# A change to a kernel

A Trainium2 kernel in raw Bass. Each change is traced through the code before it is run; then its result is given, and at the end why.

## The inputs

From the reference program:

~~~python
D_MODEL = 1024
BATCH = 1
SEQ = 1024
DEPTH = 1
DEC_BATCH = 8
DEC_SEQ = 4
PAST_LEN = 512
PAGE_SIZE = 128
MIX_WIDTH = D_MODEL
GDN_WIDTH = MIX_WIDTH // 2
GDN_HEADS = 4
GDN_DK = GDN_WIDTH // GDN_HEADS
GDN_DV = GDN_WIDTH // GDN_HEADS
GDN_CONV = 4
GDN_CHUNK = 64
DIFF_WIDTH = MIX_WIDTH - GDN_WIDTH
DIFF_HEADS = 4
DIFF_DV = DIFF_WIDTH // DIFF_HEADS
DIFF_DQK = DIFF_DV // 2
Q_BLOCK = 128
D_FF = 2816
FFN_CONV = 3
EPS = 1e-6
COL_GDN_Z = 3 * GDN_WIDTH
COL_GDN_B = 4 * GDN_WIDTH
COL_GDN_A = COL_GDN_B + GDN_HEADS
COL_DIFF = COL_GDN_A + GDN_HEADS
IN_COLS = COL_DIFF + 3 * DIFF_WIDTH
kernel_name = 'hybrid_gdn_diffattn_step'
~~~

The reference program's inputs, by name, type and shape:

~~~text
x_prompt: float32 [1, 1024, 1024]
x_sample: float32 [8, 4, 1024]
state_gdn_conv: float32 [1, 8, 3, 1536]
state_gdn_S: float32 [1, 8, 4, 128, 128]
cache_k: float32 [1, 40, 128, 4, 128]
cache_v: float32 [1, 40, 128, 4, 128]
page_table: int32 [8, 4]
state_ffn_conv: float32 [1, 8, 2, 5632]
attn_norm_g: float32 [1, 1024]
w_in: float32 [1, 1024, 3592]
gdn_conv_w: float32 [1, 4, 1536]
gdn_A_log: float32 [1, 4]
gdn_dt_bias: float32 [1, 4]
gdn_out_norm_g: float32 [1, 128]
diff_q_norm_g: float32 [1, 64]
diff_k_norm_g: float32 [1, 64]
diff_lambda_q1: float32 [1, 64]
diff_lambda_k1: float32 [1, 64]
diff_lambda_q2: float32 [1, 64]
diff_lambda_k2: float32 [1, 64]
diff_subln_g: float32 [1, 128]
w_out: float32 [1, 1024, 1024]
ffn_norm_g: float32 [1, 1024]
w_up: float32 [1, 1024, 5632]
ffn_conv_w: float32 [1, 3, 5632]
ffn_conv_b: float32 [1, 5632]
w_down: float32 [1, 2816, 1024]
~~~

## The kernel

This version passes the check below. Parts that the changes do not touch are left out, as marked.

~~~python
import math
from contextlib import ExitStack
import concourse.bass as bass
from concourse import mybir
F32 = mybir.dt.float32
F32R = mybir.dt.float32r
BF16 = mybir.dt.bfloat16
I32 = mybir.dt.int32
ALU = mybir.AluOpType
ACT = mybir.ActivationFunctionType
AX = mybir.AxisListType
P = 128
D = 1024
KT = D // P
# ... lines 15 to 18 left out
T = SEQ + NS
# ... lines 20 to 40 left out
G_PAD, F_PAD = CG - 1, CF - 1
# ... lines 42 to 141 left out
def norm_and_projection(nc, i, o, c, feat, ba, x_hi, x_lo, x_scratch, z_scratch, z_out, sem):
# ... lines 143 to 272 left out
    with nc.Block() as block:
# ... lines 274 to 391 left out
        def _(act):
# ... lines 393 to 397 left out
            def root_of(t):
# ... lines 399 to 403 left out
                nc.scalar.activation(rms[0:n, t:t + 1], square_sum[0:n, t:t + 1], ACT.Sqrt, bias=c["eps"][0:n, 0:1], scale=1.0
                                     ).then_inc(rooted, 1)
            def diagonal(t):
# ... lines 407 to 410 left out
                nc.scalar.activation(diag[t % 2][0:n, 0:n], c["ident"][0:n, 0:n], ACT.Copy, scale=rstd[0:n, t:t + 1]
                                     ).then_inc(diag_made, 1)
            def x_high(t):
                n = rows_of(t)
                act.wait_ge(valued, t + 1)
                nc.scalar.copy(x_hi[:, :, tokens(t)], value[t % 2][:, :, 0:n]).then_inc(x_hi_done, 1)
# ... lines 417 to 429 left out
            for t in range(2, NT + 1):
                root_of(t)
                diagonal(t - 1)
                x_high(t - 2)
# ... lines 434 to 436 left out
            x_high(NT - 1)
            x_high(NT)
# ... lines 439 to 443 left out
            def drain_gdn(n, s):
# ... lines 445 to 452 left out
                nc.scalar.activation(acc[s][:, 0:G_OUT], pre[s][:, 0:G_OUT], ACT.Copy,
                                     scale=c["gcol"][:, bass.ds(n, 1), NB * G_PAD:NB * G_PAD + 1].rearrange("p o r -> p (o r)")
# ... lines 455 to 471 left out
            def square_root(j):
# ... lines 473 to 476 left out
                nc.scalar.activation(root[j % 2][:, :], small[:, bank("job", j), 0:TG], ACT.Sqrt, bias=head_eps[:, e:e + 1], scale=1.0
# ... lines 478 to 484 left out
            def gate_functions():
# ... lines 486 to 491 left out
                nc.scalar.activation(a_neg[:, :, :], a_neg[:, :, :], ACT.Ln, bias=c["ones"][:, 0:1], scale=1.0).then_inc(gate_act, 1)
# ... lines 493 to 531 left out
        def _(dve):
# ... lines 533 to 563 left out
            for j, scale in enumerate((DH ** 0.5, (1.0 - LAM_INIT) * DH ** 0.5, 1.0, HALF ** 0.5)):
                nc.vector.tensor_scalar(c["gain"][:, j:j + 1], psum[0][:, 0, 2 * KT + j:2 * KT + j + 1], scale, None,
# ... lines 566 to 582 left out
            for j in range(2):
                nc.vector.tensor_tensor_reduce(out=lam_prod[:, j, :], in0=lam[:, 2 * j, :], in1=lam[:, 2 * j + 1, :], scale=1.0,
# ... lines 585 to 843 left out
def delta_and_attention(nc, i, o, c, feat, ba, key_in, at_scratch, dd_scratch, z_out, S_out, sem):
    m = Memory(nc, c["free"], c["limit"])
    W4 = [P, H, P]
    NE = 2
# ... lines 848 to 883 left out
    cut = sem("c_cut")
# ... lines 885 to 955 left out
    with nc.Block() as block:
# ... lines 957 to 1049 left out
        def _(pe):
# ... lines 1051 to 1112 left out
            def join(n, level):
# ... lines 1114 to 1125 left out
                for h in range(H):
                    for rows in blocks_of(level):
                        one, two = first_half(rows), second_half(rows)
                        if level == 0:
                            mm = nc.tensor.matmul(chain[0][rows, cols(h, 16)], AT_off[rows, h, rows], D(n)[rows, h, one],
                                                  start=True, stop=True)
                        else:
                            mm = nc.tensor.matmul(chain[0][two, cols(h, 16 << level)], AT[n % 2][one, h, two], D(n)[one, h, one],
# ... lines 1134 to 1291 left out
        def _(act):
# ... lines 1293 to 1304 left out
            def exps(a, x):
                n = (units[a][1] + 1) * P
                act.wait_ge(maxed, 2 * a + x + 1)
                nc.scalar.activation(e[a % NE][x][:, 0:n], score[x][:, 0:n], ACT.Exp, bias=nmax[:, a % NE, x:x + 1],
                                     scale=1.0, accum_out=total[:, a % NE, x:x + 1]).then_inc(expd, 1)
# ... lines 1310 to 1492 left out
def sample_stage(nc, i, o, c, feat, ba, key_in, z_scratch, S_out, o_hi, o_lo, sem):
# ... lines 1494 to 1620 left out
    with nc.Block() as block:
# ... lines 1622 to 1940 left out
        def _(act):
# ... lines 1942 to 1956 left out
            def exps(t):
                act.wait_ge(maxed, t + 1)
                nc.scalar.activation(e[t][:, 0:PAST], score[t][:, :], ACT.Exp, bias=stat[t][:, 2:3], scale=1.0,
                                     accum_out=stat[t][:, 3:4])
                nc.scalar.activation(e[t][:, PAST:PAST + NS], fresh[t][:, :], ACT.Exp, bias=stat[t][:, 2:3], scale=1.0,
# ... lines 1962 to 1965 left out
            def root(g):
# ... lines 1967 to 1969 left out
                nc.scalar.activation(roots[:, 0:width(g)], total(g)[:, 0:width(g)], ACT.Sqrt, bias=o_eps[:, :], scale=1.0
# ... lines 1971 to 2023 left out
            nc.scalar.activation(o_root[:, :], o_sq[:, :], ACT.Sqrt, bias=o_eps[:, :], scale=1.0).then_inc(act_done, 1)
# ... lines 2025 to 2027 left out
            def root_few(t):
                act.wait_ge(few_summed, t + 1)
                nc.scalar.activation(roots_few[t][:, :, :], key_ps[t][:, 0:H * SB * NL].rearrange("p (h n) -> p h n", h=H), ACT.Sqrt,
                                     bias=o_eps[:, :], scale=1.0).then_inc(few_rooted, 1)
# ... lines 2032 to 2043 left out
        def _(dve):
# ... lines 2045 to 2078 left out
            def delta_by_token():
# ... lines 2080 to 2082 left out
                for out, x, scale in ((kbg, 0, nbeg[:, :]), (kdec, 0, dec[:, :]), (vb, 1, gb[:, 1:2])):
                    nc.vector.tensor_scalar(out[:, :], bank_b[:, x * DH:(x + 1) * DH], scale, None, ALU.mult).then_inc(dve_done, 1)
# ... lines 2085 to 2216 left out
                    add_state(6)
                    add_state(7)
                    keep_map(0)
            maxes(1)
            weigh(1)
            keep_map(1)
            add_rows(0)
            delta_norm()
            dve.wait_ge(w_high, 1)
            nc.vector.tensor_tensor(c["w_lo"][0][:, :, :], c["w_raw"][0][:, :, :], r32(c["w_hi"][0][:, :, :]), ALU.subtract)
            delta_gate()
            norm_few(0)
            dve.wait_ge(head_high, 1)
            nc.vector.tensor_tensor(o_lo[:, 0, :], head_out[0], r32(o_hi[:, 0, :]), ALU.subtract)
            add_rows(1)
            norm_few(1)
    m.free()
def output_and_mlp(nc, i, o, c, feat, o_hi, o_lo, o_at, feat_at, w_at, h_scratch, g_scratch, x_scratch, sem):
    m = Memory(nc, c["free"])
    hT = feat[:, H:3 * H, :]
    head_out = [feat[:, t if t < H else 2 * H + t, :] for t in range(2 * H)]
    raw, w_hi, w_lo = c["w_raw"], c["w_hi"], c["w_lo"]
    NRW = NB * F_PAD + CF + 1
    Q = 11
    NO = 2 * KT
    HK, HB = KT // 2, T // 2
    HQ = HB // 2
    PROMPT2 = SEQ - HB
    NP = 7
    WR = 5
    TB = 88
    NTB = HB // TB
    OPB = 4 * HK * HB * 2
    def operand(name, at, n, width, parts):
        return tuple(m.at(f"{name}_{x}", [P, parts, width], F32R, at + (x == "lo") * n) for x in ("hi", "lo"))
    h_at = feat_at + 4 * H * T
    g2_at = h_at + 4 * KT * T + 96
    X_AT = {"P6": feat_at, "P1": g2_at, "P2": g2_at + OPB, "P5": o_at, "P7": o_at + OPB, "P4": o_at + 2 * OPB, "P3": o_at + 3 * OPB}
    xop = {n: operand(f"m_x{n}", at, OPB // 2, HB, HK) for n, at in X_AT.items()}
    t1 = m.at("m_t1", [P, HK, HB], F32, X_AT["P5"] + OPB // 2)
    root = m.at("m_root", [TB, 2 * NTB], F32, feat_at - 2656)
    up_raw = m.at("up_raw", [P, 2, KT, P], F32, w_at)
    sums = m.at("up_sums", [P, 4, HK, P], F32, w_at + 8192)
    W_AT = [w_at + 28672, w_at + 32768, w_at + 36864, w_at + 16384, w_at + 20480]
    wop = [operand(f"up_w{s}", at, 2048, P, HK) for s, at in enumerate(W_AT)]
    rows = m.at("f_rows", [NRW, Q * P], F32, w_at + 32768)
    col = m.at("f_col", [P, 2 * FT, NRW], F32, w_at + 40960)
    total = m.at("h_total", [P, T], F32, w_at + 44480)
    tail = m.at("f_tail", [P, 2 * FT, F_TAIL], F32, w_at + 44480)
    end_at = w_at + 49152
    u1, u2, u3 = (m.at(f"up_u{x}", [P, HB], F32, end_at + 4 * HB * x) for x in range(3))
    square = m.at("h_square", [P, HB], F32, end_at)
    diag = m.at("h_diag", [TB, NTB, TB], F32, end_at + 4 * HB * 2)
    acc = [m.at(f"f_acc{s}", [P, F_BUF], F32, h_at + 4320 * s) for s in range(2)]
    prod = m.at("f_prod", [P, T], F32, h_at + 8640)
    pre = [m.at("f_pre0", [P, F_BUF], F32, h_at + 7 * 4 * T), m.at("f_pre1", [P, F_BUF], F32, h_at + 7 * 4 * T - 4320)]
    tail_tok = m.at("f_tail_tok", [F_TAIL, 2, 4 * P], F32, h_at + 7 * 4 * T - 4320 - 4096)
    pair = [m.ps(f"f_pair{b}", [P, 2, 512]) for b in range(4)]
    bank = [pair[b // 2][:, b % 2, :] for b in range(8)]
    PX, PY, PZ, PW = (pair[b][:, :, 0:HQ] for b in range(4))
    OF = {"P1": 0, "P2": 0, "P6": 1, "P7": 1, "P4": 1, "P5": 2, "P3": 2}
# ... lines 2278 to 2284 stand in the diff
        return NP * p + order(p).index(name)
    def quad(rows_, cols_):
        return up_raw[:, rows_, cols_ * HK:(cols_ + 1) * HK, :]
    A11, A12, A21, A22 = quad(0, 0), quad(0, 1), quad(1, 0), quad(1, 1)
    S1, S2, S3, S4 = (sums[:, s, :, :] for s in range(4))
    W_OF = {"P1": A11, "P2": A12, "P3": S4, "P4": A22, "P5": S1, "P6": S2, "P7": S3}
    S_NTH = {"P7": 1, "P6": 2, "P5": 3, "P3": 4}
    one, two = slice(0, HB), slice(HB, T)
    halves = (one, two)
    def by_bank(ap):
        return ap.rearrange("p (x t) -> p x t", x=2)
    RES, RINGW, NRAW, NGOP, NGRAW = 8, 6, 3, 9, 3
    SLOT_OF = ["P1", "P6", "P2", "P7", "P5", "P4", "P3"]
    dw = [operand(f"dn_w{s}", X_AT[SLOT_OF[s // 2]] + 8192 * (s % 2), 4096, D, 1) for s in range(RES + RINGW)]
    w_in = [m.at(f"dn_raw{s}", [P, D], F32, at) for s, at in enumerate((w_at + 24576, w_at, w_at + 4096))]
    G_AT = [w_at + 8192, w_at + 20480] + [w_at + 28672 + 2816 * s for s in range(4)] + [w_at + 40960, end_at, end_at + 2816]
    dg = [operand(f"dn_g{s}", at, 1408, TG, 1) for s, at in enumerate(G_AT)]
    g_in = [m.at(f"dn_g_in{s}", [P, TG], F32, w_at + 11008 + 1408 * s) for s in range(NGRAW)]
    C = m.at("dn_C", [P, KT, T], F32, h_at)
    y_rows = [m.at(f"y_rows{x}", [P, 4, P], F32, X_AT["P4"] + 2048 * x) for x in range(16)]
    few_rows = [m.at(f"y_few{x}", [NS, 4 * P], F32, X_AT["P5"] + 2048 * x) for x in range(2)]
    tail_last = m.at("f_tail_last", [F_TAIL, 2, 2 * P], F32, X_AT["P5"] + 4096)
    STREAM = list(range(RES, FT))
    KS = [list(range(FT)), list(range(4)) + STREAM + list(range(4, RES)), STREAM + list(range(RES))]
    STEPS = [(g, k) for g in range(NG) for k in KS[g]]
    WLOADS = [u for u, (g, k) in enumerate(STEPS) if g == 0 or k >= RES]
    NTH_W = {u: x for x, u in enumerate(WLOADS)}
    STREAMED = [u for u, (g, k) in enumerate(STEPS) if k >= RES]
    NTH_S = {u: x for x, u in enumerate(STREAMED)}
    TAIL = len(STEPS) - RES
    def w_slot(u):
        g, k = STEPS[u]
        return k if k < RES else RES + NTH_S[u] % RINGW
    w_o = i["w_out"][0].rearrange("(k p) n -> p k n", p=P)
    w_u = i["w_up"][0].rearrange("(k p) n -> p k n", p=P)
    w_d = i["w_down"][0]
    loaded = [sem(f"w_loaded{s}") for s in range(2)]
    split_hi, split_lo = sem("w_split_hi"), sem("w_split_lo")
    unit_done, unit_kept = sem("unit_done"), sem("unit_kept")
    x_in = [sem("x_in_first"), sem("x_in_rest")]
    o_hi_done, o_lo_done = sem("w_o_hi_done"), sem("w_o_lo_done")
    h_out = [sem(f"h_out{u}") for u in range(NO)]
    squared, gathered, scaled_h = sem("hn_squared"), sem("hn_gathered"), sem("hn_scaled")
    t1_made, t3_made, t2_made, t4_made = (sem(f"m_{x}_made") for x in ("t1", "t3", "t2", "t4"))
    x_hi_done, x_lo_done = ({n: sem(f"m_x{n}_{x}_done") for n in ORDER} for x in ("hi", "lo"))
    totalled, rooted, inverted, diag_made, spread = (sem(f"hn_{x}") for x in ("totalled", "rooted", "inverted", "diag_made", "spread"))
    rows_in, rows_turned, rows_kept = sem("f_rows_in"), sem("f_rows_turned"), sem("f_rows_kept")
    up_in = [sem(f"up_in_{n}") for n in ("gate", "value")]
    sums_made, up_hi, up_lo, multiplied = sem("up_sums_made"), sem("up_hi"), sem("up_lo"), sem("up_multiplied")
    u1_kept, kept_11, kept = sem("up_u1_kept"), sem("up_kept_11"), sem("up_kept")
    pads, state_put, tail_kept = sem("f_pads"), sem("f_state_put"), sem("f_tail_kept")
    tap0, tap1, taps, activated, gated = (sem(f"f_{x}") for x in ("tap0", "tap1", "taps", "activated", "gated"))
    g_out = sem("g_out")
    tail_turned, tail_rows, tail_out = sem("f_tail_turned"), sem("f_tail_rows"), sem("f_tail_out")
    w_loaded, g_loaded = [sem(f"dn_w_loaded{s}") for s in range(NRAW)], [sem(f"dn_g_loaded{s}") for s in range(NGRAW)]
    b_hi, b_lo, b_done, b_out, b_kept = sem("dn_hi"), sem("dn_lo"), sem("dn_done"), sem("dn_out"), sem("dn_kept")
    c_in = [sem(f"dn_c_in{g}") for g in range(NG)]
    y_turned, y_kept, y_out = sem("y_turned"), sem("y_kept"), sem("y_out")
    ROWS_AT, ROWS_TURN = (1, 4, 6, 8), (2, 4, 6, 7)
    NTG = (FT + 3) // 4
    LAST = FT - 1
# ... lines 2346 to 2368 left out
    with nc.Block() as block:
        @block.sync
        def _(sp):
# ... lines 2372 to 2384 left out
            def store_h(u):
                n, half = u % KT, halves[u // KT]
                sp.wait_ge(unit_kept, u + 1)
                sp.dma_start(h_scratch[:, n, half], hT[:, n, half]).then_inc(h_out[u], 16)
            def load_up(p):
                if p:
                    sp.wait_ge(sums_made, 4 * p)
                    sp.wait_ge(up_lo, turn(p - 1, "P4") + 1)
# ... lines 2393 to 2408 left out
            for u in range(NO):
                if u >= 2:
                    load(u)
                if u < 2:
                    for t in ((0,), range(1, KT))[u]:
                        sp.dma_start(hT[:, t, :], x_scratch[:, t, :]).then_inc(x_in[u], 16)
# ... lines 2415 to 2428 left out
            def load_w(u):
                x, (g, k) = NTH_W[u], STEPS[u]
                if x >= NRAW:
                    sp.wait_ge(b_lo, WLOADS[x - NRAW] + 1)
                elif x:
                    sp.wait_ge(up_lo, NP * FT)
                sp.dma_start(w_in[x % NRAW][:, :], w_d[k * P:(k + 1) * P, :]).then_inc(w_loaded[x % NRAW], 16)
            def load_g(u):
                g, k = STEPS[u]
                if u >= NGRAW:
                    sp.wait_ge(b_lo, u - NGRAW + 1)
                else:
                    sp.wait_ge(up_lo, NP * FT)
                    sp.wait_ge(sums_made, 4 * FT)
                sp.dma_start(g_in[u % NGRAW][:, :], g_scratch[k][:, group_tokens(g)]).then_inc(g_loaded[u % NGRAW], 16)
            load_w(0)
            sp.wait_ge(g_out, 16 * (LAST - 1))
            for u in range(2):
                load_g(u)
                load_w(u + 1)
            store_gate(LAST - 1)
            load_g(2)
            nth = 3
            for u in range(3, len(STEPS)):
                while nth < len(WLOADS) and WLOADS[nth - NRAW] <= u - NGRAW:
                    load_w(WLOADS[nth])
                    nth += 1
                load_g(u)
                if u == 3:
                    store_tails(NTG - 2)
                if u == 6:
                    store_gate(LAST)
                if u == 10:
                    sp.wait_ge(g_out, 16 * FT)
                    sp.wait_ge(tail_out, 32 * (NTG - 1))
                    sp.wait_ge(tail_kept, 2 * FT)
                for g in range(NG):
                    if u == FT * g + 12:
                        sp.dma_start(C[:, :, group_tokens(g)], h_scratch[:, :, group_tokens(g)]).then_inc(c_in[g], 16)
            for x, (what, f) in enumerate(Y_ORDER):
                sp.wait_ge(y_kept, x + 1)
                if what == "tails":
                    store_tails(NTG - 1)
                    continue
                if what == "few":
                    dst = o["y_sample"].rearrange("b l d -> (b l) d")[:, f * 4 * P:(f + 1) * 4 * P]
                    sp.dma_start(dst, few_rows[f][:, :]).then_inc(y_out, 16)
                else:
                    a = 0 if what == "a" else SEQ // 2
                    dst = o["y_prompt"][0, a:a + SEQ // 2, f * P:(f + 1) * P].rearrange("(b p) d -> p b d", p=P)
                    sp.dma_start(dst, y_rows[2 * f + (what == "b")][:, :, :]).then_inc(y_out, 16)
            sp.wait_ge(tail_out, 32 * NTG)
            sp.wait_ge(y_out, 16 * 18)
        @block.gpsimd
        def _(pool):
            sub, add = ALU.subtract, ALU.add
            def last_sums(p):
                pool.wait_ge(sums_made, 4 * p + 2)
                if p:
                    pool.wait_ge(up_lo, NP * p)
                nc.gpsimd.tensor_tensor(S1, A21, A22, add).then_inc(sums_made, 1)
# ... lines 2490 to 2498 stand in the diff
                nc.gpsimd.tensor_tensor(hT[:, HK + j, one], hT[:, HK + j, one], hT[:, j, one], sub).then_inc(t4_made, 1)
            def put_state(p, s):
                if p:
                    pool.wait_ge(taps, 2 * p - s)
                    pool.wait_ge(tail_kept, 2 * p - s)
                nc.gpsimd.tensor_copy(samples(pre[s], F_SAMPLE, F_PAD, 0, F_PAD),
                                      col[:, s * FT + p, 0:NB * F_PAD].rearrange("p (b r) -> p b r", r=F_PAD)).then_inc(state_put, 1)
            def keep_tail(p, s):
                j = s * FT + p
                pool.wait_ge(kept, 5 * p + (3 if s else 5))
                nc.gpsimd.tensor_copy(tail[:, j, 0:F_PAD], pre[s][:, SEQ:SEQ + F_PAD])
                nc.gpsimd.tensor_copy(tail[:, j, F_PAD:F_TAIL].rearrange("p (b r) -> p b r", r=F_PAD),
                                      samples(pre[s], F_SAMPLE, F_PAD, NL, F_PAD)).then_inc(tail_kept, 1)
            last_sums(0)
            for j in range(HK):
                difference(j)
            for j in range(HK):
                last_sum(j)
            for n in ("P3", "P4"):
                pool.wait_ge(x_lo_done[n], HK)
            for s in range(2):
                pool.memset(pre[s][:, 0:F_PAD], 0.0).then_inc(pads, 1)
            for p in range(FT):
                put_state(p, 1)
                put_state(p, 0)
                keep_tail(p, 1)
                if p < LAST:
                    last_sums(p + 1)
                keep_tail(p, 0)
        @block.scalar
        def _(act):
            act.sem_inc(split_hi, CREDIT + 1)
            def high(u):
                s = u % 2
                if u >= 2:
                    act.wait_ge(loaded[s], 8 * (u - s))
                    act.wait_ge(unit_done, u - 1)
                nc.scalar.copy(w_hi[s][:, :, :], raw[s][:, :, :]).then_inc(split_hi, 1)
            def o_high(t):
                nc.scalar.copy(o_hi[:, t, :], head_out[t]).then_inc(o_hi_done, 1)
            def square_of(u):
                n, half = u % KT, halves[u // KT]
                act.wait_ge(unit_kept, u + 1)
                if n:
                    act.wait_ge(gathered, gathers(u) - 1)
                nc.scalar.activation(square[:, :] if n else total[:, half], hT[:, n, half], ACT.Square).then_inc(squared, 1)
            def roots(x):
                act.wait_ge(totalled, x + 1)
                at = slice(x * NTB, (x + 1) * NTB)
                nc.scalar.activation(root[:, at], bank[7][0:TB, 480 + x * NTB:480 + (x + 1) * NTB], ACT.Sqrt, bias=c["eps"][0:TB, :], scale=1.0
                                     ).then_inc(rooted, 1)
            def x_high(name, j):
                hi, lo = xop[name]
                if name in ("P1", "P2", "P3"):
                    n, x = (j if name == "P1" else HK + j), (1 if name == "P3" else 0)
                    act.wait_ge(scaled_h, KT * x + n + 1)
                    src = hT[:, n, halves[x]]
                    if name != "P3":
                        act.wait_ge(o_lo_done, KT - 1)
                elif name == "P5":
                    act.wait_ge(t1_made, j + 1)
                    src = t1[:, j, :]
                elif name == "P4":
                    act.wait_ge(t4_made, j + 1)
                    src = hT[:, HK + j, one]
                else:
                    act.wait_ge(t2_made if name == "P6" else t3_made, j + 1)
                    src = hT[:, j, one if name == "P6" else two]
                if name in ("P5", "P7", "P4", "P3"):
                    act.wait_ge(unit_done, NO)
                if name == "P6":
                    act.wait_ge(o_lo_done, KT - 1)
                nc.scalar.copy(hi[:, j, :], src).then_inc(x_hi_done[name], 1)
            def up_high(s):
# ... lines 2573 to 2575 left out
                else:
                    act.wait_ge(up_in[name == "P4"], 16 * (p + 1))
# ... lines 2578 to 2580 left out
                    else:
                        act.wait_ge(rows_turned, 4)
                else:
                    act.wait_ge(multiplied, s - WR + 1)
                nc.scalar.copy(wop[s % WR][0][:, :, :], W_OF[name]).then_inc(up_hi, 1)
            for t in range(1, KT):
                o_high(t)
            high(1)
            nc.scalar.preload_act_table(ACT.Sqrt)
            for u in range(NO):
                square_of(u)
                if u + 2 < NO:
                    high(u + 2)
                if u == KT:
                    roots(0)
                if u in (10, 11):
                    x_high("P1", 2 * (u - 10))
                    x_high("P1", 2 * (u - 10) + 1)
                if u in (12, 13):
                    x_high("P2", 2 * (u - 12))
                    x_high("P2", 2 * (u - 12) + 1)
                if u == NO - 2:
                    up_high(0)
                    up_high(1)
            for s in range(2, 5):
                up_high(s)
            roots(1)
            def keep_u1(p):
                act.wait_ge(multiplied, turn(p, "P1") + 1)
                if p:
                    act.wait_ge(kept, 5 * (p - 1) + 4)
                else:
                    act.wait_ge(gathered, gathers(NO - 1))
                nc.scalar.copy(by_bank(u1[:, :]), PX).then_inc(u1_kept, 1)
            def keep_11(p):
                act.wait_ge(multiplied, turn(p, "P2") + 1)
                if p:
                    act.wait_ge(taps, 2 * p)
                    act.wait_ge(tail_kept, 2 * p)
                else:
                    for n in ("P3", "P4"):
                        act.wait_ge(x_lo_done[n], HK)
                nc.scalar.copy(by_bank(pre[0][:, F_PAD:F_PAD + HB]), PX).then_inc(kept_11, 1)
            def first_tap(p, s):
                j = s * FT + p
                act.wait_ge(kept, 5 * p + (4 if s else 5))
                act.wait_ge(kept_11, p + 1)
                act.wait_ge(state_put, 2 * p + (1 if s else 2))
                if p:
                    act.wait_ge(gated, p)
                else:
                    act.wait_ge(pads, 2)
                nc.scalar.activation(acc[s][:, 0:F_OUT], pre[s][:, 0:F_OUT], ACT.Identity, scale=col[:, j, NB * F_PAD:NB * F_PAD + 1],
                                     bias=col[:, j, NRW - 1:NRW]).then_inc(tap0, 1)
            def activate(p):
                act.wait_ge(taps, 2 * p + 2)
                nc.scalar.activation(acc[0][:, 0:F_OUT], acc[0][:, 0:F_OUT], ACT.Silu).then_inc(activated, 1)
            def keep_tails(q):
                for s in range(2):
                    act.wait_ge(tail_turned, 2 * q + s + 1)
                    if q:
                        act.wait_ge(tail_out, 32 * q)
# ... lines 2643 to 2653 stand in the diff
                x_high("P4", j)
            up_high(6)
            for j in range(HK):
                x_high("P3", j)
            up_high(7)
            keep_11(0)
            up_high(8)
            up_high(9)
            def b_high(u):
                g, k = STEPS[u]
                if u in NTH_W:
                    x, s = NTH_W[u], w_slot(u)
                    act.wait_ge(w_loaded[x % NRAW], 16 * (x // NRAW + 1))
                    if k >= RES and NTH_S[u] >= RINGW:
                        act.wait_ge(b_done, STREAMED[NTH_S[u] - RINGW] + 1)
                    else:
                        act.wait_ge(multiplied, turn(LAST, SLOT_OF[s // 2]) + 1)
                    nc.scalar.copy(dw[s][0][:, 0, :], w_in[x % NRAW][:, :])
                s = u % NGOP
                act.wait_ge(g_loaded[u % NGRAW], 16 * (u // NGRAW + 1))
                if u >= NGOP:
                    act.wait_ge(b_done, u - NGOP + 1)
                elif s == 0:
                    act.wait_ge(up_lo, NP * FT)
                elif s == 1:
                    act.wait_ge(multiplied, turn(LAST, "P2") + 1)
                elif s < 6:
                    act.wait_ge(multiplied, turn(LAST, "P3") + 1)
                else:
                    act.wait_ge(gated, FT)
                nc.scalar.copy(dg[s][0][:, 0, :], g_in[u % NGRAW][:, :]).then_inc(b_hi, 1)
            for p in range(FT):
                x0 = NP * p + 3
                ahead = [x0 + w if x0 + w < NP * FT else None for w in range(NP)]
                if p:
                    first_tap(p - 1, 1)
                    up_high(ahead[0])
                    keep_u1(p)
                    first_tap(p - 1, 0)
                    up_high(ahead[1])
                    up_high(ahead[2])
                    up_high(ahead[3])
                    if p < LAST:
                        up_high(ahead[4])
                    activate(p - 1)
                    keep_11(p)
                    if p < LAST:
                        up_high(ahead[5])
                    if p % 4 == 1 and p > 1:
                        keep_tails(p // 4 - 1)
                    if p < LAST:
                        up_high(ahead[6])
                    else:
                        b_high(0)
                        b_high(1)
            first_tap(LAST, 1)
            b_high(2)
            first_tap(LAST, 0)
            b_high(3)
            b_high(4)
            activate(LAST)
# ... lines 2715 to 2721 left out
                    for s in range(2):
                        nc.scalar.copy(tail_last[:, s, :], b[0:F_TAIL, s * 2 * P:(s + 1) * 2 * P]).then_inc(y_kept if s else tail_rows, 1)
                elif what == "few":
                    nc.scalar.copy(few_rows[f][:, :], b[0:NS, :]).then_inc(y_kept, 1)
                else:
                    nc.scalar.copy(y_rows[2 * f + (what == "b")].rearrange("p b d -> p (b d)"), b[:, :]).then_inc(y_kept, 1)
        @block.vector
        def _(dve):
            sub, add, mult = ALU.subtract, ALU.add, ALU.mult
            dve.sem_inc(split_lo, CREDIT + 1)
            def low(u):
                s = u % 2
                dve.wait_ge(split_hi, done(u))
                nc.vector.tensor_tensor(w_lo[s][:, :, :], raw[s][:, :, :], r32(w_hi[s][:, :, :]), sub).then_inc(split_lo, 1)
            def residual(u):
                n, half = u % KT, halves[u // KT]
                dve.wait_ge(unit_done, u + 1)
                if u < 2:
                    dve.wait_ge(x_in[u], 16 * (KT - 1) if u else 16)
                h = by_bank(hT[:, n, half])
                nc.vector.tensor_tensor(h, pair[u % 2][:, :, 0:HQ], h, add).then_inc(unit_kept, 1)
            def gather(u):
                if u % KT == 0:
                    return
                half = halves[u // KT]
                dve.wait_ge(squared, u + 1)
                if gathers(u) > 1:
                    dve.wait_ge(gathered, gathers(u) - 1)
                nc.vector.tensor_tensor(total[:, half], total[:, half], square[:, :], add).then_inc(gathered, 1)
            def keep_rows(q):
                dve.wait_ge(rows_turned, q + 1)
                nc.vector.tensor_copy(col[:, q * Q:(q + 1) * Q, :].rearrange("p j r -> p (j r)"),
                                      bank[4 + q][:, 0:Q * NRW]).then_inc(rows_kept, 1)
            def o_low(t):
                dve.wait_ge(o_hi_done, t)
                nc.vector.tensor_tensor(o_lo[:, t, :], head_out[t], r32(o_hi[:, t, :]), sub).then_inc(o_lo_done, 1)
            def inverse(x):
                at = slice(x * NTB, (x + 1) * NTB)
                dve.wait_ge(rooted, x + 1)
                nc.vector.reciprocal(root[:, at], root[:, at]).then_inc(inverted, 1)
                dve.wait_ge(inverted, x + 1)
                if x:
                    dve.wait_ge(spread, x)
                nc.vector.tensor_tensor(diag[:, :, :], over(c["ident"][0:TB, 0:TB], 1, [TB, NTB, TB]), over(root[:, at], 2, [TB, NTB, TB]), mult
                                        ).then_inc(diag_made, 1)
            def scale(x, n):
                dve.wait_ge(spread, x + 1)
                dve.wait_ge(h_out[KT * x + n], 16)
                h = by_bank(hT[:, n, halves[x]])
                nc.vector.scalar_tensor_tensor(out=h, in0=h, scalar=c["cols"][:, KT + n:KT + n + 1], in1=PW, op0=mult, op1=mult
                                               ).then_inc(scaled_h, 1)
            def x_low(name, j):
                hi, lo = xop[name]
                dve.wait_ge(x_hi_done[name], j + 1)
                if name in ("P1", "P2", "P3"):
                    src = hT[:, j if name == "P1" else HK + j, two if name == "P3" else one]
                elif name == "P5":
                    src = t1[:, j, :]
                elif name == "P4":
                    src = hT[:, HK + j, one]
                else:
# ... lines 2783 to 2789 stand in the diff
                nc.vector.tensor_tensor(hT[:, j, one], hT[:, j, two], hT[:, j, one], add).then_inc(t2_made, 1)
            def first_sums(p):
                for s in range(2):
                    dve.wait_ge(up_in[s], 16 * (p + 1))
                if p == 0:
                    dve.wait_ge(unit_done, NO - 1)
                else:
                    dve.wait_ge(sums_made, 4 * p)
                nc.vector.tensor_tensor(S3, A11, A21, sub).then_inc(sums_made, 1)
                dve.wait_ge(sums_made, 4 * p + 1)
                nc.vector.tensor_tensor(S2, A22, S3, sub).then_inc(sums_made, 1)
            def up_low(s):
                dve.wait_ge(up_hi, s + 1)
                hi, lo = wop[s % WR]
                nc.vector.tensor_tensor(lo[:, :, :], W_OF[order(s // NP)[s % NP]], r32(hi[:, :, :]), sub).then_inc(up_lo, 1)
            for t in range(1, KT):
                o_low(t)
            low(1)
            for u in range(NO):
                residual(u)
                gather(u)
                if u + 2 < NO:
                    low(u + 2)
                if u in ROWS_TURN:
                    keep_rows(ROWS_TURN.index(u))
                if u == KT:
                    inverse(0)
                if KT < u <= KT + 4:
                    scale(0, 2 * (u - KT - 1))
                    scale(0, 2 * (u - KT - 1) + 1)
                if u in (10, 11):
                    x_low("P1", 2 * (u - 10))
                    x_low("P1", 2 * (u - 10) + 1)
                if u in (12, 13):
                    x_low("P2", 2 * (u - 12))
                    x_low("P2", 2 * (u - 12) + 1)
                if u == NO - 2:
                    up_low(0)
                    up_low(1)
                    first_sums(0)
            for s in range(2, 5):
                up_low(s)
            inverse(1)
# ... lines 2833 to 2843 stand in the diff
                dve.wait_ge(multiplied, turn(p, "P6") + 1)
                dve.wait_ge(u1_kept, p + 1)
                if p:
                    dve.wait_ge(kept, 5 * p)
                else:
                    dve.wait_ge(gathered, gathers(NO - 1))
                plus(by_bank(u2[:, :]), PY, by_bank(u1[:, :])).then_inc(kept, 1)
            def keep_u3(p):
                dve.wait_ge(multiplied, turn(p, "P7") + 1)
                plus(by_bank(u3[:, :]), PY, by_bank(u1[:, :])).then_inc(kept, 1)
            def second_half(p, s, u):
                x = pre[s]
                a = F_PAD + HB
                plus(x[:, a:a + HQ], PZ[:, 0, :], u[:, 0:HQ])
                plus(x[:, a + HQ:F_PAD + SEQ], PZ[:, 1, 0:PROMPT2 - HQ], u[:, HQ:PROMPT2])
                plus(samples(x, F_SAMPLE, F_PAD, F_PAD, NL), PZ[:, 1, PROMPT2 - HQ:HQ].rearrange("p (b l) -> p b l", b=NB),
                     u[:, PROMPT2:HB].rearrange("p (b l) -> p b l", b=NB)).then_inc(kept, 1)
            def keep_22(p):
                dve.wait_ge(multiplied, turn(p, "P5") + 1)
                dve.wait_ge(kept, 5 * p + 2)
                if p:
                    dve.wait_ge(taps, 2 * p - 1)
                    dve.wait_ge(tail_kept, 2 * p - 1)
                else:
                    for n in ("P5", "P6", "P7", "P4", "P3"):
                        dve.wait_ge(x_lo_done[n], HK)
                second_half(p, 1, u3)
            def keep_21(p):
                dve.wait_ge(multiplied, turn(p, "P4") + 1)
                plus(by_bank(pre[1][:, F_PAD:F_PAD + HB]), PY, by_bank(u1[:, :])).then_inc(kept, 1)
            def keep_12(p):
                dve.wait_ge(multiplied, turn(p, "P3") + 1)
                if p:
                    dve.wait_ge(tail_kept, 2 * p)
                dve.wait_ge(kept, 5 * p + 4)
                second_half(p, 0, u2)
            def tap(p, s, t):
                j, n = s * FT + p, 2 * p + 2 - s
                dve.wait_ge(tap0 if t == 1 else tap1, n)
                nc.vector.scalar_tensor_tensor(
                    out=acc[s][:, 0:F_OUT], in0=pre[s][:, t:t + F_OUT], scalar=col[:, j, NB * F_PAD + t:NB * F_PAD + t + 1],
                    in1=acc[s][:, 0:F_OUT], op0=mult, op1=add).then_inc(tap1 if t == 1 else taps, 1)
            def gate(p):
                dve.wait_ge(activated, p + 1)
                dve.wait_ge(taps, 2 * p + 2)
                if p:
                    dve.wait_ge(g_out, 16 * p)
                nc.vector.tensor_tensor(prod[:, 0:SEQ], acc[0][:, 0:SEQ], acc[1][:, 0:SEQ], mult)
# ... lines 2892 to 2906 stand in the diff
            up_low(7)
            first_sums(1)
            keep_21(0)
            up_low(8)
            up_low(9)
            def b_low(u):
                dve.wait_ge(b_hi, u + 1)
                if u in NTH_W:
                    s = w_slot(u)
                    nc.vector.tensor_tensor(dw[s][1][:, 0, :], w_in[NTH_W[u] % NRAW][:, :], r32(dw[s][0][:, 0, :]), sub)
                s = u % NGOP
                nc.vector.tensor_tensor(dg[s][1][:, 0, :], g_in[u % NGRAW][:, :], r32(dg[s][0][:, 0, :]), sub).then_inc(b_lo, 1)
            for p in range(1, FT):
                x0 = NP * p + 3
                keep_12(p - 1)
                up_low(x0)
                tap(p - 1, 1, 1)
                up_low(x0 + 1)
                keep_u2(p)
                up_low(x0 + 2)
                tap(p - 1, 1, 2)
                up_low(x0 + 3)
                tap(p - 1, 0, 1)
                keep_u3(p)
                if p < LAST:
                    up_low(x0 + 4)
                tap(p - 1, 0, 2)
                keep_22(p)
                if p < LAST:
                    first_sums(p + 1)
                    up_low(x0 + 5)
                else:
                    b_low(0)
                keep_21(p)
                gate(p - 1)
                if p < LAST:
                    up_low(x0 + 6)
                else:
                    b_low(1)
            def b_keep(g, f):
                if g < 2 and f == KT - 1:
                    dve.wait_ge(b_done, FT * (g + 1))
                else:
                    dve.wait_ge(b_out, (KT - 1) * g + f + 1)
                if f == 0:
                    dve.wait_ge(c_in[g], 16)
                at = group_tokens(g)
                nc.vector.tensor_tensor(C[:, f, at], bank[f][:, 0:TG], C[:, f, at], add).then_inc(b_kept, 1)
            keep_12(LAST)
            tap(LAST, 1, 1)
            b_low(2)
            tap(LAST, 1, 2)
            tap(LAST, 0, 1)
            b_low(3)
            tap(LAST, 0, 2)
            b_low(4)
            gate(LAST)
            for u in range(5, len(STEPS)):
                b_low(u)
                if u % FT == 2 and u > FT:
                    for f in range(KT):
# ... lines 2968 to 2971 left out
        def _(pe):
# ... lines 2973 to 2986 left out
            def spread_roots(x):
                pe.wait_ge(diag_made, x + 1)
                if x:
                    pe.wait_ge(scaled_h, KT)
# ... lines 2991 to 3015 left out
            def product(p, name, js=range(HK)):
                s = turn(p, name)
                if js[0] == 0:
                    pe.wait_ge(up_lo, s + 1)
                    if name == "P1":
# ... lines 3021 to 3024 left out
                    if name == "P6":
# ... lines 3026 to 3029 left out
                    if name == "P2":
                        pe.wait_ge(u1_kept, p + 1)
                    if name == "P7":
                        pe.wait_ge(kept, 5 * p + 1)
                    if name == "P4":
                        pe.wait_ge(kept, 5 * p + 2)
                    if name == "P5":
# ... lines 3037 to 3040 left out
                    if name == "P3":
                        pe.wait_ge(kept, 5 * p + 3)
                w_, x_ = wop[s % WR], xop[name]
                for j in js:
                    if p == 0:
                        pe.wait_ge(x_lo_done[name], j + 1)
                    for x, (a, t) in enumerate(PARTS):
                        for b in range(2):
                            mm = nc.tensor.matmul(pair[OF[name]][:, b, 0:HQ], w_[a][:, j, :], x_[t][:, j, b * HQ:(b + 1) * HQ],
                                                  start=(name in FIRST_IN and j + x == 0), stop=(name in LAST_IN and j == HK - 1 and x == 2),
                                                  skip_group_check=True)
                if js[-1] == HK - 1:
                    mm.then_inc(multiplied, 1)
            def turn_tails(q):
                pe.wait_ge(tail_kept, 8 * q + 8)
                for s in range(2):
                    if q:
                        pe.wait_ge(tail_rows, 2 * q)
                    else:
                        pe.wait_ge(scaled_h, 2 * KT)
# ... lines 3061 to 3063 left out
            product(0, "P1")
            totals(1)
            product(0, "P2", range(0, 2))
            spread_roots(1)
            product(0, "P2", range(2, 4))
            for name in ORDER0[2:]:
                product(0, name)
            for p in range(1, FT):
                for name in ORDER:
                    product(p, name)
                    if p % 4 == 1 and p > 1 and name == "P7":
# ... lines 3075 to 3161 left out
~~~

## The check

Each version is built for the chip and then run in the instruction-level simulator with its race detector on. The run must end, and the outputs must be finite and agree with the reference within bounds. A version can fail by a data race, a semaphore race, a deadlock, NaN or inf, wrong values, a read of memory that it has not written, or a refusal by the build. The simulator fills memory that was never written with NaN and refuses most reads of bytes that still belong to an earlier tile.

## Change 1, to the kernel above

~~~diff
--- before.py
+++ after.py
@@ -2278,7 +2278,7 @@
     FIRST_IN = ("P1", "P6", "P5")
     LAST_IN = ("P2", "P4", "P3")
     ORDER = ["P1", "P6", "P2", "P7", "P5", "P4", "P3"]
-    ORDER0 = ["P1", "P2", "P5", "P6", "P7", "P4", "P3"]
+    ORDER0 = ["P1", "P2", "P6", "P7", "P5", "P4", "P3"]
     def order(p):
         return ORDER if p else ORDER0
     def turn(p, name):
@@ -2490,9 +2490,10 @@
                 pool.wait_ge(sums_made, 4 * p + 3)
                 nc.gpsimd.tensor_tensor(S4, A12, S2, sub).then_inc(sums_made, 1)
             def difference(j):
-                pool.wait_ge(scaled_h, KT + j + 1)
+                pool.wait_ge(scaled_h, KT + HK + j + 1)
+                pool.wait_ge(t2_made, j + 1)
                 pool.wait_ge(unit_done, NO)
-                nc.gpsimd.tensor_tensor(t1[:, j, :], hT[:, j, two], hT[:, j, one], sub).then_inc(t1_made, 1)
+                nc.gpsimd.tensor_tensor(t1[:, j, :], hT[:, HK + j, two], hT[:, j, one], sub).then_inc(t1_made, 1)
             def last_sum(j):
                 pool.wait_ge(x_lo_done["P2"], j + 1)
                 pool.wait_ge(t2_made, j + 1)
@@ -2643,11 +2644,11 @@
                     nc.scalar.copy(tail_tok[:, s, 0:4 * P], bank[6 + s][0:F_TAIL, 0:4 * P]).then_inc(tail_rows, 1)
             keep_u1(0)
             for j in range(HK):
-                x_high("P5", j)
-            for j in range(HK):
                 x_high("P6", j)
             for j in range(HK):
                 x_high("P7", j)
+            for j in range(HK):
+                x_high("P5", j)
             nc.scalar.preload_act_table(ACT.Silu)
             up_high(5)
             for j in range(HK):
@@ -2783,7 +2784,6 @@
                     src = hT[:, j, one if name == "P6" else two]
                 nc.vector.tensor_tensor(lo[:, j, :], src, r32(hi[:, j, :]), sub).then_inc(x_lo_done[name], 1)
             def token_sums(j):
-                dve.wait_ge(t1_made, j + 1)
                 dve.wait_ge(scaled_h, KT + HK + j + 1)
                 nc.vector.tensor_tensor(hT[:, j, two], hT[:, HK + j, two], hT[:, j, two], sub).then_inc(t3_made, 1)
                 dve.wait_ge(t3_made, j + 1)
@@ -2833,11 +2833,11 @@
             for n in range(HK):
                 scale(1, n)
             for j in range(HK):
-                x_low("P5", j)
                 scale(1, HK + j)
+                token_sums(j)
                 if j:
-                    token_sums(j - 1)
-            token_sums(HK - 1)
+                    x_low("P6", j - 1)
+            x_low("P6", HK - 1)
             def plus(out, a, b):
                 return nc.vector.tensor_tensor(out, a, b, add)
             def keep_u2(p):
@@ -2892,15 +2892,15 @@
                 nc.vector.tensor_tensor(prod[:, SEQ:T].rearrange("p (b l) -> p b l", b=NB), samples(acc[0], F_SAMPLE, F_PAD, 0, NL),
                                         samples(acc[1], F_SAMPLE, F_PAD, 0, NL), mult).then_inc(gated, 1)
             for j in range(HK):
-                x_low("P6", j)
-            for j in range(HK):
                 x_low("P7", j)
             keep_u2(0)
             up_low(5)
             for j in range(HK):
-                x_low("P4", j)
+                x_low("P5", j)
             keep_u3(0)
             up_low(6)
+            for j in range(HK):
+                x_low("P4", j)
             for j in range(HK):
                 x_low("P3", j)
             keep_22(0)
~~~

### Trace

1. The hunks, in order.
- `ORDER0`: the p = 0 turns become P1 0, P2 1, P6 2, P7 3, P5 4, P4 5, P3 6. P5 moves from 2 to 4, P6 from 3 to 2, P7 from 4 to 3.
- `difference(j)` on Pool: new waits on `scaled_h` and `t2_made`; the first operand is now `hT[:, HK + j, two]`.
- ACT: the `x_high` loops run P6, P7, P5.
- `token_sums`: the wait on `t1_made` goes.
- DVE: the `x_low("P5", j)` calls leave the scale loop. `token_sums(j)` follows `scale(1, HK + j)` at once, and `x_low("P6", j - 1)` trails it.
- DVE: x_low runs P7, keep_u2, up_low(5), P5, keep_u3, up_low(6), P4, P3.

2. Is t1 still the same value? Call the scaled quadrants B11 = `hT[j, one]`, B12 = `hT[j, two]`, B21 = `hT[HK+j, one]`, B22 = `hT[HK+j, two]`. `token_sums` puts B22 − B12 into `hT[j, two]` (t3), then t3 + B11 into `hT[j, one]` (t2). The old t1 was B12 − B11. The new one is B22 − t2 = B22 − (B22 − B12 + B11) = B12 − B11, provided `hT[j, one]` holds t2 when read. `pool.wait_ge(t2_made, j + 1)` guarantees that. Only one or two fp32 roundings differ.

3. Is B22 scaled when Pool reads it? `scaled_h` gets 8 from half 0, 4 from `scale(1, 0..3)`, then one per `scale(1, HK + j)`. j = 0 needs 8+4+1 = 13, which is the increment of `scale(1, 4)`; j = 3 needs 16, the last one. The waits are exact.

4. The removed `t1_made` wait in `token_sums` protected Pool's read of B12 and B11 from being overwritten. Does anything still read those old values? Pool now reads t2 instead. P1's operand reads B11: `x_high("P1")` on ACT is followed by `x_low("P1")` on DVE, which waits `x_hi_done[name]`, and both precede `token_sums` on DVE. The store `h_scratch` reads hT, but `scale` waits `h_out[KT * x + n]` for both halves. No reader is left exposed.

5. DVE read-after-write inside the new loop. `token_sums(0)` comes right after `scale(1, 4)`, and it waits `scaled_h` ≥ 13, that instruction's own completion. t2 waits `t3_made`. `x_low("P6", j - 1)` waits `x_hi_done["P6"]`, which ACT raises only after `t2_made`. The Trainium skill's Vector page warns that the automatic DRAIN after each Vector op does not make such reads safe; here each has a semaphore.

6. Does the new loop deadlock? `x_low("P6", 0)` stands after `token_sums(1)`. It needs ACT's `x_high("P6", 0)`, which needs `t2_made` 1, raised by `token_sums(0)`. ACT must first pass up_high(2..4), `roots(1)` and `keep_u1(0)`.
- up_high(2..4) are now P6, P7, P5, whose sums rank 2, 1, 3 in `S_NTH`. DVE makes 1 and 2 in `first_sums(0)`; Pool makes 3 in `last_sums(0)`, before any `difference`.
- `roots(1)` needs totals(1), which PE issues after P1. `keep_u1(0)` needs `multiplied` 1, from P1. PE's P2 waits `u1_kept` 1, then spread_roots(1) lets DVE scale. No link points backward.

7. ACT and Pool afterwards. x_high P7 needs t3, already made. x_high P5 needs `t1_made`: Pool waits t2, `scaled_h` 16 at most and `unit_done` NO, none of them dependent on P5 or later. Then up_high(5) waits `multiplied` 1; x_high P4 needs t4, which Pool makes after the four differences from `x_lo_done["P2"]` and t2; up_high(6) waits 2. up_high(7), (8), (9) wait 3, 4, 5, which are now P6, P7, P5.

8. DVE and PE afterwards. `x_low("P7")`, then `keep_u2(0)` waits `multiplied` turn P6 + 1 = 3. PE's P6 needs `up_lo` 3 and x_lo P6, both earlier on DVE. Could up_low(5) hold x_low P5 in a cycle? It waits `up_hi` 6, which ACT reaches after x_high P5, so it depends on Pool, not on x_low P5. `keep_u3(0)` waits 4: P7 needs `kept` 1, `up_lo` 4 and x_lo P7, all done. `keep_22(0)` waits 5: P5 needs `up_lo` 5 and x_lo P5, both before it. P4 needs `kept` 2 and `up_lo` 6; P3 needs `kept` 3 and up_lo(6)'s increment, 7. The chain ends. For p = 1, `load_up` waits `up_lo` 6, which up_low(5) meets, so `first_sums(1)` can run.

9. PSUM. P6, P7, P4 share pair 1 and P5, P3 share pair 2; each first one is in `FIRST_IN` and still comes first. P7 waits `kept` 1 and P4 `kept` 2, so PY is read before it changes; P3 waits `kept` 3. While DVE reads pair 1 for u3, PE may write P5 into pair 2, other banks. The initial waits of P6 and P5 are left out. Still, x_lo P6 and P5 follow residual(15) and keep_rows on DVE, so those earlier readers of pairs 1 and 2 are done.

10. Memory overlays. t1 sits at `X_AT["P5"] + OPB // 2`, the P5 lo half: the subtraction in x_low P5 is in place, element for element. The o region is released by `unit_done` NO, kept in `difference` and in `x_high`. P6 goes to feat rows 0..3 and waits `o_lo_done` KT − 1, kept too. u3 overlays `diag`: keep_u3(0) now waits `multiplied` 4 instead of 5. PE issued spread_roots(1) inside P2, and matmuls complete in program order by the tensor engine page, so diag's readers are finished.

11. Does a new late read by Pool of `hT[HK + j, two]` meet the writes of `pre`, which overlays rows 5 to 7? `keep_11(0)` is on ACT after x_high P5, which waited `t1_made` 4. `keep_22(0)` waits `x_lo_done["P5"]` HK, also behind t1. Pool's own memset waits x_lo P3 and P4, whose ACT halves follow x_high P5. acc and prod come later still, behind `kept`. All ordered.

12. Weight slots: turns 2, 3, 4 keep slots 2, 3, 4 whatever names they carry. Part of `up_high`'s condition for s < WR is left out. Matmul and subtraction both take the name from `order`, so contents agree. The fp32 operands on Pool are all SBUF, legal.

13. Weighing: the riskiest new access is Pool's read of t2 and B22 with the reverse guard removed; `pool.wait_ge(t2_made, j + 1)` closes the front, and x_high P5's `t1_made` wait closes the back. The algebra holds and no cycle was found. The left-out waits are the remaining doubt. The forecast is that the version passes.

Verdict before the run: it passes the check (chance of passing: 92 in 100).

### Result

The version passed the check. It also gave the right result on a Trainium2 chip.

## Why change 1 passed

A near version deadlocked:

~~~text
DeadlockException: Deadlock detected!
simulate(): machine quiescent with 42 timeline(s) still parked — deadlock:
  core 0 I-10023: parked on SemWait { wait: SyncWait { sync_type: semaphore, id: 159, ant_name: Some("up_lo"), wait_mode: sem_ge_imm, wait_value: Some(6), wait_reg: None }, receive_overhead_ns: 0 }
  core 0 I-10455: parked on SemWait { wait: SyncWait { sync_type: semaphore, id: 128, ant_name: Some("hn_scaled"), wait_mode: sem_ge_imm, wait_value: Some(13), wait_reg: None }, receive_overhead_ns: 8 }
[cut]
~~~

From that version to this one:

~~~diff
--- before.py
+++ after.py
@@ -2831,6 +2831,7 @@
                 up_low(s)
             inverse(1)
+            for n in range(HK):
+                scale(1, n)
             for j in range(HK):
-                scale(1, j)
                 scale(1, HK + j)
                 token_sums(j)
~~~

The easiest place to break is the DVE loop that now calls `token_sums(j)` straight after `scale(1, HK + j)`. `token_sums(j)` waits `scaled_h` at `KT + HK + j + 1`. With KT = 8 and HK = 4, j = 0 needs 13. That semaphore is raised only by `scale` on DVE itself, so all the increments must stand earlier on the same in-order queue. `for n in range(HK): scale(1, n)` supplies 9 to 12, and `scale(1, 4)` supplies 13.

The near version called `scale(1, j)` inside the loop. Before `token_sums(0)` only `scale(1, 0)` and `scale(1, 4)` had run, so the count was 8 + 2 = 10. DVE then waited for its own later instructions. The message shows I-10455 parked on `hn_scaled` with value 13; likely this is Pool's `difference(0)`, though `token_sums(0)` waits for the same value. I-10023, parked on `up_lo` 6, is likely `load_up(1)` on the sync queue, since `turn(0, "P4") + 1` is 6; `up_low(5)` lies beyond the blocked point.

The rule comes from the code: a wait counts increments, whichever tile made them, so the count implies the loop order. With the order kept, `pool.wait_ge(t2_made, j + 1)` makes the new t1 equal B12 − B11.

The trace in hindsight. The forecast was right. Step 3 decided it: it recounted 8 + 4 + 1 = 13 at `scale(1, 4)` and 16 at the last, which is the count the near version broke; step 6 then followed the remaining chain without finding a cycle. Steps 9 and 12 partly rested on left-out lines: the first waits of P6 and P5, and the condition in `up_high` for early slots. The pass shows no fault there in this run, and the chip run also gave the right result.

To carry over. When a consumer is moved into the loop that feeds a counting semaphore on the same queue, recount the increments issued before its first wait, since reordering the producers changes what each value means.
